# A change to a kernel

A Trainium2 kernel in raw Bass for eight cores. Each change is traced through the code before it is run; then its result is given, and at the end why.

## The inputs

From the reference program:

~~~python
D_MODEL = 1024
BATCH = 16
SEQ = 256
DEPTH = 2
DEC_BATCH = 8
DEC_SEQ = 2048
PAST_LEN = 256
GRID_W = 64
N_CONV_LAYERS = (DEPTH + 1) // 2
N_ATTN_LAYERS = DEPTH // 2
SC_WIDTH = D_MODEL // 2
SC_KERNEL = 3
CF_WIDTH = D_MODEL // 2
CF_KERNEL = 31
GQA_HEADS = 8
GQA_KV_HEADS = 2
GQA_HEAD_DIM = 64
MLA_HEADS = 8
MLA_Q_LORA = 384
MLA_KV_LORA = 256
MLA_NOPE = 64
MLA_ROPE = 32
MLA_V = 64
FFN_HIDDEN = ((8 * D_MODEL // 3 + 255) // 256) * 256
ROPE_THETA = 10000.0
NORM_EPS = 1e-6
Q_BLOCK = 128
N_MOD = 6
CONV_IN = 3 * SC_WIDTH + 2 * CF_WIDTH
CONV_MIX = SC_WIDTH + CF_WIDTH
GQA_Q = GQA_HEADS * GQA_HEAD_DIM
GQA_KV = GQA_KV_HEADS * GQA_HEAD_DIM
ATTN_IN = GQA_Q + 2 * GQA_KV + MLA_Q_LORA + MLA_KV_LORA + MLA_ROPE
ATTN_MIX = GQA_Q + MLA_HEADS * MLA_V
def setup_inputs(seed: int = 0) -> dict:
    key = jax.random.key(seed)
    ks = iter(jax.random.split(key, 40))
    f32 = jnp.float32
    def nrm(shape, scale=1.0):
        return jax.random.normal(next(ks), shape, f32) * scale
    def gain(shape):
        return 1.0 + nrm(shape, 0.05)
    na, nc = N_ATTN_LAYERS, N_CONV_LAYERS
    return {
        "x_prompt": nrm((BATCH, SEQ, D_MODEL)),
        "x_sample": nrm((DEC_BATCH, DEC_SEQ, D_MODEL)),
        "cache_gqa_k": nrm((DEC_BATCH, na, PAST_LEN, GQA_KV_HEADS, GQA_HEAD_DIM)),
        "cache_gqa_v": nrm((DEC_BATCH, na, PAST_LEN, GQA_KV_HEADS, GQA_HEAD_DIM)),
        "cache_mla_ckv": nrm((DEC_BATCH, na, PAST_LEN, MLA_KV_LORA)),
        "cache_mla_krope": nrm((DEC_BATCH, na, PAST_LEN, MLA_ROPE)),
        "c": nrm((DEC_BATCH, D_MODEL)),
        "c_ctx": nrm((D_MODEL,)),
        "ada_w": nrm((DEPTH, D_MODEL, N_MOD * D_MODEL), 0.5 * D_MODEL ** -0.5),
        "ada_b": nrm((DEPTH, N_MOD * D_MODEL), 0.02),
        "norm_pre": gain((DEPTH, 2, D_MODEL)),
        "norm_post": gain((DEPTH, 2, D_MODEL)),
        "conv_w_in": nrm((nc, D_MODEL, CONV_IN), D_MODEL ** -0.5),
        "conv_sc_w": nrm((nc, SC_KERNEL, SC_WIDTH), SC_KERNEL ** -0.5),
        "conv_cf_b_in": nrm((nc, 2 * CF_WIDTH), 0.02),
        "conv_cf_dw_w": nrm((nc, CF_KERNEL, CF_WIDTH), CF_KERNEL ** -0.5),
        "conv_cf_dw_b": nrm((nc, CF_WIDTH), 0.02),
        "conv_cf_ln_g": gain((nc, CF_WIDTH)),
        "conv_cf_ln_b": nrm((nc, CF_WIDTH), 0.02),
        "conv_w_out": nrm((nc, CONV_MIX, D_MODEL), CONV_MIX ** -0.5),
        "conv_b_out": nrm((nc, D_MODEL), 0.02),
        "attn_w_in": nrm((na, D_MODEL, ATTN_IN), D_MODEL ** -0.5),
        "attn_q_norm": gain((na, GQA_HEAD_DIM)),
        "attn_k_norm": gain((na, GQA_HEAD_DIM)),
        "attn_q_a_norm": gain((na, MLA_Q_LORA)),
        "attn_w_q_b": nrm((na, MLA_Q_LORA, MLA_HEADS * (MLA_NOPE + MLA_ROPE)), MLA_Q_LORA ** -0.5),
        "attn_kv_a_norm": gain((na, MLA_KV_LORA)),
        "attn_w_kv_b": nrm((na, MLA_KV_LORA, MLA_HEADS * (MLA_NOPE + MLA_V)), MLA_KV_LORA ** -0.5),
        "attn_w_out": nrm((na, ATTN_MIX, D_MODEL), ATTN_MIX ** -0.5),
        "ffn_w_gate": nrm((DEPTH, D_MODEL, FFN_HIDDEN), D_MODEL ** -0.5),
        "ffn_w_up": nrm((DEPTH, D_MODEL, FFN_HIDDEN), D_MODEL ** -0.5),
        "ffn_w_down": nrm((DEPTH, FFN_HIDDEN, D_MODEL), FFN_HIDDEN ** -0.5),
    }
~~~

## The kernel

This version passes the check below. Parts that the changes do not touch are left out, as marked.

~~~python
import numpy as np
import concourse.bass as bass
import concourse.mybir as mybir
from concourse.bass_utils import run_bass_kernel_spmd
F32 = mybir.dt.float32
BF16 = mybir.dt.bfloat16
AF = mybir.ActivationFunctionType
ALU = mybir.AluOpType
D = 1024
NS = 2048
NP_ = 512
NT = NS + NP_
# ... lines 13 to 16 left out
NK = 256 + NT
# ... lines 18 to 24 left out
LAT_BLOCKS = [b for b in ATT_BLOCKS if b[4] == 0]
CTX_BLOCKS = [b for b in ATT_BLOCKS if b[4] == 1]
CONV_BLOCKS = LAT_BLOCKS + CTX_BLOCKS
# ... lines 28 to 40 left out
        for _i, _b in enumerate(CTX_BLOCKS):
# ... lines 42 to 77 left out
class Sig:
    def __init__(self, nc, name, marks):
        self.h = nc.alloc_semaphore(name)
        self.name = name
        self.n = 0
        self.known = marks.get(name)
        self.mine = {}
    def inc(self, key, by=1):
        self.n += by
        self.mine[key] = self.n
        return self.h, by
# ... lines 89 to 99 stand in the diff
        b = self.ids[at]
        self.i += width
        self.free = []
        for k in range(b, b + width):
            if k in self.book and self.book[k] not in self.free:
                self.free.append(self.book[k])
            self.book[k] = (sig, sig_key)
        self.of[key] = b
# ... lines 108 to 133 stand in the diff
        yield
def build_pass(marks):
    nc = bass.Bass("TRN2", target_bir_lowering=False)
    def din(name, shape):
# ... lines 138 to 144 stand in the diff
    ckrT_d = din("ckrT", [32, 256])
    cols_d = din("cols", [128, NCOL])
# ... lines 147 to 152 left out
    wckv_d = din("wckv", [128, 8, 256])
    wkr_d = din("wkr", [128, 8, 96])
# ... lines 155 to 160 left out
    wdn_d = din("wdn", [2, 8, 128, NHC, 128])
    C64_d = din("C64", [128, NS])
# ... lines 163 to 174 stand in the diff
    def sb(name, shape, dt, at=None):
        n_sb[0] += 1
        n = (int(np.prod(shape[1:])) * size[dt] + 63) // 64 * 64
        o = off[0] if at is None else at
        if at is None:
            off[0] += n
        assert o + n <= ARENA1, (name, o + n)
        return nc.alloc_sbuf_tensor_at("%s_%d" % (name, n_sb[0]), list(shape), dt, offset=o)
    X0 = off[0]
    xblk = [sb("xblk%d" % i, [128, 8, 512], F32) for i in range(2)]
    ident_b = sb("ident_b", [128, 128], BF16)
    ones_b = sb("ones_b", [128, 128], BF16)
# ... lines 187 to 191 left out
    Acoef = sb("Acoef", [128, 2, 2, 8, 2], F32)
# ... lines 193 to 201 stand in the diff
    qrs = sb("qrs", [128, 4, 512], F32, at=T0)
    S0 = off[0]
    sqb = [sb("sqb%d" % i, [128, 4, 512], BF16) for i in range(2)]
# ... lines 205 to 208 left out
    HB = [sb("HB%d" % i, [128, 8, 1280], BF16, at=P0 + i * 20480) for i in range(2)]
    F0 = P0 + 2 * 20480
# ... lines 211 to 218 left out
    o = F0
# ... lines 220 to 226 stand in the diff
    QG = [sb("QG%d" % i, [128, 4, 1280], BF16, at=o + i * 10240) for i in range(2)]
# ... lines 228 to 238 left out
    q0_ = o + NK * 2
# ... lines 240 to 251 stand in the diff
    VM = [sb("VM%d" % i, [128, 22, 192], BF16, at=o + i * 8448) for i in range(2)]; o += 2 * 8448
# ... lines 253 to 260 left out
    def o1(c, grp, lt, n):
# ... lines 262 to 274 stand in the diff
        return Acoef[:, l, s, c, v:v + 1]
    def B_(l, s, c, v):
        return mod[:, l, 3 * s * 8 + c, v:v + 1]
# ... lines 278 to 280 left out
    def sig(name):
        s = Sig(nc, name, marks)
        sigs.append(s)
        return s
# ... lines 285 to 291 left out
    mod_ok = sig("modulation_step")
    x_ld = [sig("x_loaded%d" % i) for i in range(2)]
    x_st = [sig("x_stored%d" % i) for i in range(2)]
    nsq = [sig("out_squared"), sig("x_squared")]
    nsm = sig("norm_summed")
    nrs = sig("norm_rstd")
    nt = sig("norm_scaled")
    nh = sig("norm_modulated")
    ntp = sig("out_scaled")
    nx = sig("x_added")
# ... lines 302 to 324 left out
# ... lines 325 to 331 stand in the diff
    ks = sig("k_stats_summed")
    ka = sig("k_act")
    kd = sig("k_dve")
# ... lines 335 to 358 left out
    jobs = [(("in", b[0]), None, (0, 0), b) for b in CONV_BLOCKS]
# ... lines 360 to 369 stand in the diff
        if sub_layer == (1, 0):
# ... lines 371 to 376 left out
    def pe_prog(pe):
        side = Riders()
# ... lines 379 to 408 stand in the diff
                for kc in range(8):
                    i = pe.matmul(ps[b][:, 2 * j:2 * j + 2], w[:, kc, j * 128:(j + 1) * 128], cs_b[:, kc, :],
                                  start=(kc == 0), stop=(kc == 7))
            i.then_inc(*ada_mm.inc((l, ng)))
            yield from idle(2)
        def wout(l, w, cat):
            for bi, (gt, grp, lt, n, v) in enumerate(ATT_BLOCKS):
# ... lines 416 to 421 left out
                for nch in range(8):
# ... lines 423 to 425 left out
                    for kc in range(8):
# ... lines 427 to 434 stand in the diff
            for gi, blocks in enumerate(FFN_GROUPS):
# ... lines 436 to 442 stand in the diff
                    pe.wait_ge(*wgu_ld[s].at((l, gi, hc)))
                    for (gt, lt, n, v) in blocks:
                        if hc == 0:
                            pe.wait_ge(*nh.at((h_key(l, 1, gt), 7)))
                        for half, who in ((0, "g"), (1, "u")):
# ... lines 448 to 450 left out
                            for kc in range(8):
# ... lines 452 to 458 stand in the diff
                    pe.wait_ge(*wdn_ld[s].at((l, gi, nch)))
                    for (gt, lt, n, v) in blocks:
# ... lines 461 to 469 left out
                        side.tick()
# ... lines 471 to 490 stand in the diff
                    for u in bk.free:
# ... lines 492 to 496 left out
                if ci:
# ... lines 498 to 504 stand in the diff
                b = bk.take(("dw", ci, bi), dwv, (ci, bi))
                for u in bk.free:
# ... lines 507 to 533 left out
        for bi in range(last + 1):
# ... lines 535 to 574 left out
        for bi, (gt, grp, lt, n, v) in enumerate(ATT_BLOCKS):
# ... lines 576 to 582 left out
            for kc in range(8):
# ... lines 584 to 603 stand in the diff
            side.tick(2)
            b = bk.take(("v", gt), kd, ("v", gt))
            for u in bk.free:
                pe.wait_ge(*u[0].at(u[1]))
            for t4 in range(n // 128):
                for kc in range(8):
                    i = pe.matmul(ps[b][:, t4 * 128:(t4 + 1) * 128], h[:, kc, lt + t4 * 128:lt + (t4 + 1) * 128],
# ... lines 611 to 616 stand in the diff
                pe.wait_ge(*u[0].at(u[1]))
            pe.matmul(ps[b][:, :n], blk64_b[:], sqb[0][:, 0, :n], start=True, stop=True).then_inc(*ks.inc(("k", gt)))
            pe.wait_ge(*ka.at(("csq", gt, 1)))
# ... lines 620 to 649 left out
        for bi, (gt, grp, lt, n, v) in enumerate(ATT_BLOCKS):
# ... lines 651 to 751 left out
# ... lines 752 to 759 stand in the diff
        hist = [[], []]
        def norm(no):
# ... lines 762 to 770 stand in the diff
                if no and jobs[no - 1][1 + part] is not None:
                    act.wait_ge(*(nx, nt)[part].at((jobs[no - 1][0], 7)))
                r = nrsb[part][:, :n]
                act.activation(r, ps[bn.of[(key, part)]][:, :n], AF.Ln, bias=epsc[:, 0:1], scale=1.0 / D).then_inc(*nrs.inc((key, part, "ln")))
                act.wait_ge(*nrs.at((key, part, "ln")))
                act.activation(r, r, AF.Exp, scale=-0.5).then_inc(*nrs.inc((key, part, "exp")))
            if sub_layer is not None:
# ... lines 778 to 783 left out
# ... lines 784 to 796 stand in the diff
                if sub_layer is not None:
# ... lines 798 to 810 stand in the diff
        def wout(l, bias):
# ... lines 812 to 818 stand in the diff
                    o = out_chunk((l, 0), nch, grp, lt, n)
                    if bias is None:
# ... lines 821 to 835 stand in the diff
                            act.wait_ge(*hid.at(t_hist[-4]))
                        act.wait_ge(*gum.at(("g", l, hc, gt)))
# ... lines 838 to 844 stand in the diff
                        act.activation(HB[gi][:, nch, lt:lt + n], ps[bk.of[("dn", l, nch, gt)]][:, :n], AF.Copy
                                       ).then_inc(*dnv.inc((l, nch, gt)))
                        side.tick()
# ... lines 848 to 868 stand in the diff
                act.wait_ge(*cin.at(("s", ci, bi)))
                act.activation(tmpf[k % 4][:, :n], ps[bk.of[("s", ci, bi)]][:, :n], AF.Sigmoid, bias=cv("cfbin", 4 + ci), scale=1.0
                               ).then_inc(*cact.inc(("s", ci, bi)))
                if ci:
# ... lines 873 to 879 stand in the diff
                               ).then_inc(*dwv.inc((ci, bi)))
                side.tick()
        side.drain()
# ... lines 883 to 910 left out
        for bi in range(len(CONV_BLOCKS)):
# ... lines 912 to 934 left out
        for bi, (gt, grp, lt, n, v) in enumerate(ATT_BLOCKS):
            if bi == 3:
                side.drain()
            if bi:
# ... lines 939 to 942 left out
                act.wait_ge(*kd.at(("rdone", before)))
                act.wait_ge(*kd.at(("cn", before, 1)))
            act.wait_ge(*km.at(("k", gt)))
            p = ps[bk.of[("k", gt)]][:, :n]
# ... lines 947 to 962 stand in the diff
            act.wait_ge(*ka.at(("kln", gt)))
            act.activation(rsb[0][:, :n], rsb[0][:, :n], AF.Exp, scale=-0.5).then_inc(*ka.inc(("krs", gt)))
# ... lines 965 to 983 left out
        for bi, (gt, grp, lt, n, v) in enumerate(ATT_BLOCKS):
# ... lines 985 to 1029 left out
        for u, (j, kc, (gt, grp, lt, n, v), first, last) in enumerate(UNITS):
# ... lines 1031 to 1039 left out
        side.drain()
    done_at = {LAST_UNIT[j]: (j,) for j in range(len(HEADS))}
# ... lines 1042 to 1062 stand in the diff
                    dve.tensor_tensor(x[:, c, :n], x[:, c, :n], t, ALU.add).then_inc(*nx.inc((key, c)))
                    if c % 2:
# ... lines 1065 to 1089 stand in the diff
                                  colv[:, c0:c0 + 2], ALU.add).then_inc(*mod_ok.inc((l, ng, v)))
            j, s = ng // 4 % 3, ng // 12
            c0 = (l * 2 + s) * 8
            if ng % 4 == 3 and j:
                dve.wait_ge(*mod_ok.at((l, ng, 1)))
                for v in range(2):
                    if j == 1:
                        dve.scalar_tensor_tensor(Acoef[:, l, s, :, v], mod[:, l, (3 * s + 1) * 8:(3 * s + 2) * 8, v], 1.0,
                                                 colv[:, COLS["npre"] + c0:COLS["npre"] + c0 + 8], ALU.add, ALU.mult
                                                 ).then_inc(*mod_ok.inc((l, "A", s, v)))
                    else:
                        dve.tensor_tensor(Gcoef[:, l, s, :, v], mod[:, l, (3 * s + 2) * 8:(3 * s + 3) * 8, v],
                                          colv[:, COLS["npost"] + c0:COLS["npost"] + c0 + 8], ALU.mult
                                          ).then_inc(*mod_ok.inc((l, "G", s, v)))
                dve.wait_ge(*mod_ok.at((l, "A" if j == 1 else "G", s, 1)))
            yield
        def wout(l, bias):
            for (gt, grp, lt, n, v) in ATT_BLOCKS:
                for nch in range(8):
                    if nch % 2:
# ... lines 1110 to 1112 left out
                        if bias is None:
# ... lines 1114 to 1128 stand in the diff
                            dve.wait_ge(*dnm.at((l, 7, FFN_GROUPS[0][-1][0])))
                        dve.wait_ge(*silu.at((l, hc, gt)))
                        dve.wait_ge(*gum.at(("u", l, hc, gt)))
# ... lines 1132 to 1145 stand in the diff
# ... lines 1146 to 1149 left out
        dve.tensor_scalar(ident_b[:], iot[:], 0.0, None, ALU.is_equal).then_inc(*const_ok.inc("all"))
# ... lines 1151 to 1162 stand in the diff
                dve.wait_ge(*dwm.at((ci - 1, last)))
            for j in range(31):
# ... lines 1165 to 1171 stand in the diff
                                         tmpf[k % 4][:, :n], ALU.add, ALU.mult).then_inc(*zg.inc((ci, bi)))
                if ci:
# ... lines 1174 to 1180 stand in the diff
        dve.wait_ge(*dwm.at((3, last)))
# ... lines 1182 to 1207 left out
        for bi in range(last + 1):
# ... lines 1209 to 1233 left out
        for bi, (gt, grp, lt, n, v) in enumerate(ATT_BLOCKS):
# ... lines 1235 to 1247 left out
                dve.tensor_tensor(tmpf[1][:, :n], tmpf[1][:, :n], tmpf[2][:, :n], ALU.add).then_inc(*kd.inc(("kc", gt)))
# ... lines 1249 to 1309 left out
        for bi, (gt, grp, lt, n, v) in enumerate(ATT_BLOCKS):
# ... lines 1311 to 1337 left out
        dve.tensor_copy(epsc[:], epsc[:]).then_inc(*qd.inc("all"))
# ... lines 1339 to 1386 left out
    def pool_prog(pool):
# ... lines 1388 to 1406 left out
        for ng in range(8):
# ... lines 1408 to 1410 left out
        for ng in range(8, 16):
# ... lines 1412 to 1414 left out
        for ng in range(16, 22):
# ... lines 1416 to 1418 left out
        for ng in range(22, 24):
# ... lines 1420 to 1425 left out
        ada1 = [0]
        def ffn(l):
            hist = []
            d_hist = []
            for gi, blocks in enumerate(FFN_GROUPS):
                lastb = blocks[-1][0]
                for hc in range(NHC):
# ... lines 1433 to 1435 left out
                    pool.dma_start(out=wgu[s][:], in_=wgu_d[l, hc]).then_inc(*wgu_ld[s].inc((l, gi, hc), 16))
                    hist.append(("u", l, hc, lastb))
                    if l == 0 and gi == 0:
                        while ada1[0] < 24 and (ada1[0] < 4 or hc >= (2 * ada1[0] + 9) // 3 + 3):
                            ng = ada1[0]
                            ada1[0] += 1
                            if ng >= 4:
                                pool.wait_ge(*ada_mm.at((1, ng - 4)))
                            pool.dma_start(out=awb1[ng % 4][:], in_=ada_w_d[1, ng]).then_inc(*aw1_ld[ng % 4].inc(ng, 16))
                for nch in range(8):
# ... lines 1446 to 1448 left out
                    pool.dma_start(out=wdb[s][:], in_=wdn_d[l, nch]).then_inc(*wdn_ld[s].inc((l, gi, nch), 16))
# ... lines 1450 to 1452 left out
# ... lines 1453 to 1462 stand in the diff
# ... lines 1463 to 1474 left out
        for bi, (gt, grp, lt, n, v) in enumerate(ATT_BLOCKS):
# ... lines 1476 to 1494 left out
        for bi, (gt, grp, lt, n, v) in enumerate(ATT_BLOCKS):
# ... lines 1496 to 1524 left out
    def sp_prog(sp):
        sp.dma_start(out=colv[:], in_=cols_d).then_inc(*c_ld.inc("all", 16))
        def load(no):
            key, sub_layer, after, (gt, grp, lt, n, v) = jobs[no]
            if no >= 2:
                before = jobs[no - 2]
                if before[1] is not None:
                    sp.wait_ge(*x_st[no % 2].at(before[0]))
                if before[2] is not None:
                    sp.wait_ge(*nt.at((before[0], 7)))
            src = x_d if sub_layer in (None, (0, 0)) else x_scr[2 * sub_layer[0] + sub_layer[1] - 1]
# ... lines 1536 to 1547 stand in the diff
            else:
                before = LAT_BLOCKS[LAT_NO[gt] - 1][0]
                sp.wait_ge(*kd.at(("rdone", before)))
# ... lines 1551 to 1567 left out
        for no in range(last_pp - 1):
# ... lines 1569 to 1581 left out
        for gt, cn in ((2048, 0), (2304, 256)):
            sp.wait_ge(*kd.at(("v", gt)))
        sp.dma_start(out=nk_d, in_=kout[:]).then_inc(*o_st.inc("k", 16))
        sp.dma_start(out=nckv_d, in_=ckvo[:]).then_inc(*o_st.inc("c", 16))
        sp.dma_start(out=nv_d, in_=vout[:]).then_inc(*o_st.inc("all", 16))
        for no in (last_pp - 2, last_pp - 1):
# ... lines 1588 to 1591 left out
        for bi, (gt, grp, lt, n, v) in enumerate(ATT_BLOCKS):
# ... lines 1593 to 1600 left out
        for no in range(last_pp, len(jobs) + 2):
# ... lines 1602 to 1620 left out
def kernel(x_prompt, x_sample, cache_gqa_k, cache_gqa_v, cache_mla_ckv, cache_mla_krope, c, c_ctx,
# ... lines 1622 to 1649 left out
    wkvb = kmajor(f(attn_w_kv_b)[0]).reshape(128, 2, 8, 128)
# ... lines 1651 to 1670 left out
# ... lines 1671 to 1677 stand in the diff
        m["cckvT"] = g(cckv[i].T.reshape(2, 128, 256).transpose(1, 0, 2))
        m["ckrT"] = g(ckr[i].T)
        rows["crow"] = f(c)[i].reshape(8, 128)
        m["cols"] = g(np.concatenate([rows[k] for k in COLS], axis=0).T)
# ... lines 1682 to 1688 stand in the diff
    nv = [np.asarray(R[i]["nv"]).transpose(1, 0, 2).reshape(NP_, 128) for i in range(8)]
# ... lines 1690 to 1696 left out
~~~

## The check

Each version is built for the chip and then run in the instruction-level simulator with its race detector on. The run must end, and the outputs must be finite and agree with the reference within bounds. A version can fail by a data race, a semaphore race, a deadlock, NaN or inf, wrong values, a read of memory that it has not written, or a refusal by the build. The simulator fills memory that was never written with NaN and refuses most reads of bytes that still belong to an earlier tile.

## Change 1, to the kernel above

~~~diff
--- before.py
+++ after.py
@@ -89,11 +89,11 @@
     def at(self, key):
         return self.h, (0 if self.known is None else self.known[key])
 class Banks:
-    def __init__(self, ids, book):
+    def __init__(self, ids, book, of):
         self.ids = ids
         self.i = 0
         self.book = book
-        self.of = {}
+        self.of = of
         self.free = []
     def take(self, key, sig, sig_key, width=1):
         at = self.i % len(self.ids)
@@ -108,26 +108,27 @@
         return b
 class Riders:
     def __init__(self):
-        self.queue = []
+        self.queue = ([], [])
         self.live = []
-        self.since = 0
-        self.need = 0
-        self.done = 0
-    def push(self, gen, gap):
-        self.queue.append((gen, gap))
+        self.since = [0, 0]
+        self.need = [0, 0]
+        self.done = [0, 0]
+    def push(self, gen, gap, lane=0):
+        self.queue[lane].append((gen, gap))
     def tick(self, times=1):
         for _ in range(times):
-            if self.queue and self.since >= self.need:
-                gen, self.need = self.queue.pop(0)
-                self.live.append(gen)
-                self.since = 0
-            self.since += 1
-            for gen in list(self.live):
+            for lane in range(2):
+                if self.queue[lane] and self.since[lane] >= self.need[lane]:
+                    gen, self.need[lane] = self.queue[lane].pop(0)
+                    self.live.append((gen, lane))
+                    self.since[lane] = 0
+                self.since[lane] += 1
+            for gen, lane in list(self.live):
                 if next(gen, "end") == "end":
-                    self.live.remove(gen)
-                    self.done += 1
+                    self.live.remove((gen, lane))
+                    self.done[lane] += 1
     def drain(self, upto=None):
-        while (self.queue or self.live) if upto is None else self.done < upto:
+        while (self.queue[0] or self.queue[1] or self.live) if upto is None else self.done[0] < upto:
             self.tick()
 def idle(ticks):
     for _ in range(ticks):
@@ -138,7 +139,7 @@
         return nc.dram_tensor(name, list(shape), F32, kind="ExternalInput").ap()
     def dout(name, shape):
         return nc.dram_tensor(name, list(shape), F32, kind="ExternalOutput").ap()
-    x_d = din("x", [128, 8, NT])
+    x_d = din("x", [128, 8 * NT])
     ckT_d = din("ckT", [128, 2, 256])
     cv_d = din("cv", [128, 2, 2, 64])
     cckvT_d = din("cckvT", [128, 2, 256])
@@ -163,12 +164,14 @@
     S64_d = din("S64", [128, NS])
     C32_d = din("C32", [128, NS])
     S32_d = din("S32", [128, NS])
-    y_d = dout("y", [128, 8, NT])
+    y_d = dout("y", [128, 8 * NT])
     nk_d = dout("nk", [128, NP_])
     nv_d = dout("nv", [128, 4, 128])
     nckv_d = dout("nckv", [128, 2, NP_])
     nkr_d = dout("nkr", [32, NP_])
-    x_scr = nc.dram_tensor("x_scr", [3, 128, 8, NT], F32).ap()
+    x_scr = nc.dram_tensor("x_scr", [3, 128, 8 * NT], F32).ap()
+    def x_block(t, gt, n):
+        return t[:, 8 * gt:8 * (gt + n)].rearrange("p (c n) -> p c n", c=8)
     size = {F32: 4, BF16: 2}
     off = [ARENA0]
     n_sb = [0]
@@ -193,9 +196,8 @@
     Gcoef = sb("Gcoef", [128, 2, 2, 8, 2], F32)
     ntmp = [sb("ntmp%d" % i, [128, 512], F32) for i in range(4)]
     NSW0 = off[0]
-    nsqA = [sb("nsqA%d" % i, [128, 2, 512], BF16) for i in range(2)]
-    nsqB = [sb("nsqB%d" % i, [128, 2, 512], BF16) for i in range(2)]
-    tpost = [sb("tpost%d" % i, [128, 512], F32) for i in range(2)]
+    nsqA = [sb("nsqA%d" % i, [128, 2, 512], BF16) for i in range(4)]
+    nsqB = [sb("nsqB%d" % i, [128, 2, 512], BF16) for i in range(4)]
     nrsb = [sb("nrs%d" % i, [128, 512], F32) for i in range(2)]
     T0 = off[0]
     tmpf = [sb("tmpf%d" % i, [128, 512], F32) for i in range(4)]
@@ -220,7 +222,7 @@
     actb = sb("actb", [128, NHC, 1280], BF16, at=o); o += 56320
     wdb = [sb("wdb%d" % i, [128, NHC, 128], BF16, at=o + i * 5632) for i in range(2)]; o += 2 * 5632
     wgu = [sb("wgu%d" % i, [128, 8, 256], BF16, at=o + i * 4096) for i in range(3)]; o += 3 * 4096
-    awb1 = [sb("awbx%d" % i, [128, 8, 256], BF16, at=(o, S0)[i // 2] + i % 2 * 4096) for i in range(4)]
+    awb1 = [sb("awbx%d" % i, [128, 8, 256], BF16, at=S0 + i * 4096 if i < 3 else o) for i in range(4)]
     o = P0
     QM = HB
     o += 2 * 20480
@@ -240,12 +242,12 @@
     wq = sb("wq_s", [128, 8, 512], BF16, at=q0_)
     wqa = sb("wqa_s", [128, 8, 384], BF16, at=q0_ + 8192)
     o += 4 * NK * 2
-    wckv = sb("wckv_s", [128, 8, 256], BF16, at=o)
-    wkvb = sb("wkvb_s", [128, 2, 1024], BF16, at=o); o += 4096
+    wckv = sb("wckv_s", [128, 8, 256], BF16, at=F0 + 16384)
     wk = sb("wk_s", [128, 8, 128], BF16, at=q0_ + 14336)
     wv = sb("wv_s", [128, 8, 128], BF16, at=S0 + 6144)
-    wkr = sb("wkr_s", [128, 8, 96], BF16, at=F0 + 16384)
+    wkr = sb("wkr_s", [128, 8, 96], BF16, at=q0_ + 16384)
     wqb = sb("wqb_s", [128, 3, 768], BF16, at=NSW0 + 4096)
+    wkvb = sb("wkvb_s", [128, 2, 1024], BF16, at=NSW0 + 4096 + 4608)
     rpb = sb("rpb", [128, 2, 512], BF16, at=S0 + 10240)
     nsw = [sb("nsw%d" % i, [128, 512], F32, at=NSW0 + i * 2048) for i in range(2)]
     o = X0
@@ -262,13 +264,15 @@
         return QM[grp][:, 2 * c + 1, lt:lt + n] if c < 4 else oKG[grp][:, c - 4, lt:lt + n]
     psum = nc.alloc_psum_tensor("psum", [128, 8, 512], F32)
     ps = [psum[:, i, :] for i in range(8)]
-    book = {}
-    bk = Banks(range(6), book)
-    bq = Banks(range(8), book)
-    bs = Banks(range(4), book)
-    bv = Banks((4, 5, 6), book)
-    bp = Banks((7,), book)
-    bn = Banks((6, 7), book)
+    book, of = {}, {}
+    bk = Banks(range(6), book, of)
+    bq = Banks(range(8), book, of)
+    bs = Banks(range(4), book, of)
+    bv = Banks((4, 5, 6), book, of)
+    bp = Banks((7,), book, of)
+    bn = Banks((6, 7), book, of)
+    bn1 = Banks((7,), book, of)
+    ba = Banks((6,), book, of)
     def cv(name, i=0):
         return colv[:, COLS[name] + i:COLS[name] + i + 1]
     def A_(l, s, c, v):
@@ -325,7 +329,7 @@
     dnm = sig("down_summed")
     dnv = sig("down_evacuated")
     kw_ld = sig("k_weights_loaded")
-    krw_ld = sig("k_rope_weights_loaded")
+    cw_ld = sig("c_weights_loaded")
     cst_ld = sig("cache_loaded")
     rk_ld = sig("k_rope_loaded")
     km = sig("k_projected")
@@ -360,10 +364,23 @@
     for sub_layer, after in (((0, 0), (0, 1)), ((0, 1), (1, 0)), ((1, 0), (1, 1)), ((1, 1), None)):
         jobs += [((sub_layer, b[0]), sub_layer, after, b) for b in ATT_BLOCKS]
     job_no = {j[0]: i for i, j in enumerate(jobs)}
-    POST_GAP = 8
-    LAST_GAP = 17
-    N_BEFORE = (8 + 6 + 16 + 6, 8 + 6 + 16 + 6 + 6 + 24 + 6)
+    GAP = {}
+    for _k in jobs:
+        _s, _b = _k[1], _k[3]
+        if _s is None:
+            GAP[_k[0]] = 5
+        elif _s[1] == 0:
+            GAP[_k[0]] = 24 if _b[0] == 2048 else 8 if _b[1] == 0 else 12
+        elif _s == (0, 1):
+            GAP[_k[0]] = 8 if _b[1] else 12
+        else:
+            GAP[_k[0]] = 4 if _b[1] else 12
+    N_BEFORE = (6 + 6, 6 + 6 + 6 + 6)
     n_in = len(CONV_BLOCKS)
+    def gap(no):
+        return GAP[jobs[no][0]]
+    def norm_bank(no):
+        return bn1 if jobs[no][1] == (0, 0) and jobs[no][3][1] else bn
     def h_key(l, s, gt):
         return {(0, 0): "in", (0, 1): (0, 0), (1, 0): (0, 1), (1, 1): (1, 0)}[l, s], gt
     def out_pair(sub_layer, c, grp, lt, n):
@@ -379,30 +396,31 @@
         sq_i = [0, 0]
         def norm(no):
             key, sub_layer, after, (gt, grp, lt, n, v) = jobs[no]
-            for part in (0, 1):
-                if (sub_layer, after)[part] is None:
-                    continue
-                buf = (nsqA, nsqB)[part]
-                yield
+            def sums(part):
+                bank = norm_bank(no)
+                b = bank.take((key, part), nrs, (key, part, "ln"))
+                for u in bank.free:
+                    pe.wait_ge(*u[0].at(u[1]))
                 for c in range(0, 8, 2):
-                    if c == 0:
-                        b = bn.take((key, part), nrs, (key, part, "ln"))
-                        for u in bn.free:
-                            pe.wait_ge(*u[0].at(u[1]))
                     pe.wait_ge(*nsq[part].at((key, c)))
+                    buf = (nsqA, nsqB)[part][sq_i[part] % 4]
+                    sq_i[part] += 1
                     for i in range(2):
-                        m = pe.matmul(ps[b][:, :n], ones_b[:], buf[sq_i[part] % 2][:, i, :n], start=(c + i == 0), stop=(c + i == 7))
+                        m = pe.matmul(ps[b][:, :n], ones_b[:], buf[:, i, :n], start=(c + i == 0), stop=(c + i == 7))
                     m.then_inc(*nsm.inc((key, part, c)))
-                    sq_i[part] += 1
-                    yield
-                if part == 0:
-                    yield from idle(2 if after else 5)
-                else:
-                    yield from idle(5)
+            yield from idle(5)
+            if sub_layer is not None:
+                sums(0)
+                if after is None:
+                    yield from idle(7)
+                    return
+                yield from idle(9)
+            sums(1)
+            yield from idle(8)
         def ada(l, ng):
             w, ld = (awb0[ng % 5], aw_ld[ng % 5]) if l == 0 else (awb1[ng % 4], aw1_ld[ng % 4])
-            b = bn.take(("ada", l, ng), mod_ok, (l, ng, 1))
-            for u in bn.free:
+            b = ba.take(("ada", l, ng), mod_ok, (l, ng, 1))
+            for u in ba.free:
                 pe.wait_ge(*u[0].at(u[1]))
             pe.wait_ge(*ld.at(ng))
             for j in range(2):
@@ -427,8 +445,8 @@
                         i = pe.matmul(ps[b][:, :n], w[:, kc, nch * 128:(nch + 1) * 128], cat(kc, gt, grp, lt, n),
                                       start=(kc == 0), stop=(kc == 7))
                     i.then_inc(*wom.inc((l, gt, nch)))
-                    side.tick(2)
-                side.push(norm(job_no[((l, 0), gt)]), LAST_GAP if gt == 2304 else POST_GAP)
+                    side.tick()
+                side.push(norm(job_no[((l, 0), gt)]), gap(job_no[((l, 0), gt)]))
         def ffn(l):
             wi = 0
             di = 0
@@ -436,7 +454,7 @@
                 side.drain(first_job(l, gi) + 3)
                 if l == 0 and gi == 0:
                     for ng in range(24):
-                        side.push(ada(1, ng), 2)
+                        side.push(ada(1, ng), 2, 1)
                 for hc in range(NHC):
                     s = wi % 3
                     wi += 1
@@ -452,7 +470,7 @@
                                 i = pe.matmul(ps[b][:, :n], wgu[s][:, kc, half * 128:(half + 1) * 128],
                                               HB[gi][:, kc, lt:lt + n], start=(kc == 0), stop=(kc == 7))
                             i.then_inc(*gum.inc((who, l, hc, gt)))
-                        side.tick(ffn_ticks(l, gi, hc))
+                        side.tick()
                 for nch in range(8):
                     s = di % 2
                     di += 1
@@ -471,20 +489,20 @@
                 if l == 0 and gi == 0:
                     side.drain()
                 for (gt, lt, n, v) in blocks:
-                    side.push(norm(job_no[((l, 1), gt)]), POST_GAP)
+                    side.push(norm(job_no[((l, 1), gt)]), gap(job_no[((l, 1), gt)]))
         pe.wait_ge(*cs_ok.at("ctx"))
         for ng in range(8):
-            side.push(ada(0, ng), 1)
+            side.push(ada(0, ng), 2, 1)
         side.drain()
         pe.wait_ge(*const_ok.at("all"))
         for no in range(n_in):
-            side.push(norm(no), 5)
+            side.push(norm(no), gap(no))
         last = len(CONV_BLOCKS) - 1
         for ci in range(4):
             pe.wait_ge(*wst_ld[ci % 2].at(ci))
             for bi, (gt, grp, lt, n, v) in enumerate(CONV_BLOCKS):
                 if ci == 0:
-                    side.drain(8 + bi + 1)
+                    side.drain(bi + 1)
                     pe.wait_ge(*nh.at((h_key(0, 0, gt), 7)))
                 for half, who in ((0, "a"), (1, "s")):
                     b = bk.take((who, ci, bi), zg, (ci, bi))
@@ -498,7 +516,7 @@
                     side.tick()
             if ci == 0:
                 for ng in range(8, 24):
-                    side.push(ada(0, ng), 2)
+                    side.push(ada(0, ng), 2, 1)
             pe.wait_ge(*dgs.at(("dw", ci)))
             for bi, (gt, grp, lt, n, v) in enumerate(CONV_BLOCKS):
                 pe.wait_ge(*zg.at((ci, min(bi + 1, last))))
@@ -584,20 +602,9 @@
                 i = pe.matmul(ps[b][:, :n], wk[:, kc, :], h[:, kc, lt:lt + n], start=(kc == 0), stop=(kc == 7))
             i.then_inc(*km.inc(("k", gt)))
             side.tick(2)
-            for cc in range(2):
-                b = bk.take(("c", gt, cc), kd, ("cn", gt, cc))
-                for u in bk.free:
-                    pe.wait_ge(*u[0].at(u[1]))
-                for kc in range(8):
-                    i = pe.matmul(ps[b][:, :n], wckv[:, kc, cc * 128:(cc + 1) * 128], h[:, kc, lt:lt + n],
-                                  start=(kc == 0), stop=(kc == 7))
-                i.then_inc(*km.inc(("c", gt, cc)))
-                side.tick(2)
             b = bk.take(("kr", gt), ka, ("krf", gt))
             for u in bk.free:
                 pe.wait_ge(*u[0].at(u[1]))
-            if bi == 0:
-                pe.wait_ge(*krw_ld.at("all"))
             for kc in range(8):
                 i = pe.matmul(ps[b][0:96, :n], wkr[:, kc, :], h[:, kc, lt:lt + n], start=(kc == 0), stop=(kc == 7))
             i.then_inc(*km.inc(("kr", gt)))
@@ -611,6 +618,17 @@
                                   wv[:, kc, :], start=(kc == 0), stop=(kc == 7))
             i.then_inc(*km.inc(("v", gt)))
             side.tick(2)
+            if bi == 0:
+                pe.wait_ge(*cw_ld.at("all"))
+            for cc in range(2):
+                b = bk.take(("c", gt, cc), kd, ("cn", gt, cc))
+                for u in bk.free:
+                    pe.wait_ge(*u[0].at(u[1]))
+                for kc in range(8):
+                    i = pe.matmul(ps[b][:, :n], wckv[:, kc, cc * 128:(cc + 1) * 128], h[:, kc, lt:lt + n],
+                                  start=(kc == 0), stop=(kc == 7))
+                i.then_inc(*km.inc(("c", gt, cc)))
+                side.tick(2)
             pe.wait_ge(*ka.at(("ksq", gt)))
             b = bk.take(("kst", gt), ka, ("kln", gt))
             for u in bk.free:
@@ -752,8 +770,6 @@
         side.drain()
     def first_job(l, gi):
         return N_BEFORE[l] + 3 * gi
-    def ffn_ticks(l, gi, hc):
-        return 2 if l == 1 and gi == 0 and hc < 8 else 1
     def act_prog(act):
         side = Riders()
         sq_i = [0, 0]
@@ -762,9 +778,9 @@
             key, sub_layer, after, (gt, grp, lt, n, v) = jobs[no]
             def squares(part, c, src):
                 h = hist[part]
-                if len(h) >= 2:
-                    act.wait_ge(*nsm.at(h[-2]))
-                act.activation((nsqA, nsqB)[part][len(h) % 2][:, :, :n], src, AF.Square).then_inc(*nsq[part].inc((key, c)))
+                if len(h) >= 4:
+                    act.wait_ge(*nsm.at(h[-4]))
+                act.activation((nsqA, nsqB)[part][len(h) % 4][:, :, :n], src, AF.Square).then_inc(*nsq[part].inc((key, c)))
                 h.append((key, part, c))
             def rstd(part):
                 act.wait_ge(*nsm.at((key, part, 6)))
@@ -784,13 +800,12 @@
                 for c in range(0, 8, 2):
                     squares(0, c, out_pair(sub_layer, c, grp, lt, n))
                     yield
-                yield
+                yield from idle(2)
                 rstd(0)
-                yield
                 if after is None:
-                    yield from idle(4)
+                    yield from idle(6)
                     return
-                yield
+                yield from idle(3)
             else:
                 act.wait_ge(*x_ld[no % 2].at(key))
             for c in range(0, 8, 2):
@@ -798,13 +813,13 @@
                     act.wait_ge(*nx.at((key, c + 1)))
                 squares(1, c, xblk[no % 2][:, c:c + 2, :n])
                 yield
-            yield
+            yield from idle(2)
             rstd(1)
-            yield
+            yield from idle(3)
             l, s = after
             for c in range(8):
                 act.wait_ge(*nt.at((key, c)))
-                act.activation(HB[grp][:, c, lt:lt + n], ntmp[c % 4][:, :n], AF.Identity, bias=B_(l, s, c, v), scale=1.0
+                act.activation(HB[grp][:, c, lt:lt + n], ntmp[(8 * no + c) % 3][:, :n], AF.Identity, bias=B_(l, s, c, v), scale=1.0
                                ).then_inc(*nh.inc((key, c)))
                 if c % 2:
                     yield
@@ -812,7 +827,7 @@
             for (gt, grp, lt, n, v) in ATT_BLOCKS:
                 for nch in range(8):
                     if nch % 2:
-                        side.tick(2)
+                        side.tick()
                         continue
                     act.wait_ge(*wom.at((l, gt, nch)))
                     p = ps[bk.of[("wo", l, gt, nch)]][:, :n]
@@ -821,15 +836,15 @@
                         act.activation(o, p, AF.Copy).then_inc(*wov.inc((l, gt, nch)))
                     else:
                         act.activation(o, p, AF.Identity, bias=cv(bias, nch), scale=1.0).then_inc(*wov.inc((l, gt, nch)))
-                    side.tick(2)
-                side.push(norm(job_no[((l, 0), gt)]), LAST_GAP if gt == 2304 else POST_GAP)
+                    side.tick()
+                side.push(norm(job_no[((l, 0), gt)]), gap(job_no[((l, 0), gt)]))
         def ffn(l):
             t_hist = []
             for gi, blocks in enumerate(FFN_GROUPS):
                 side.drain(first_job(l, gi) + 3)
                 if l == 0 and gi == 0:
                     for ng in range(24):
-                        side.push(idle(2), 2)
+                        side.push(idle(2), 2, 1)
                 for hc in range(NHC):
                     for (gt, lt, n, v) in blocks:
                         if len(t_hist) >= 4:
@@ -838,7 +853,7 @@
                         act.activation(tmpf[len(t_hist) % 4][:, :n], ps[bk.of[("g", l, hc, gt)]][:, :n], AF.Silu
                                        ).then_inc(*silu.inc((l, hc, gt)))
                         t_hist.append((l, hc, gt))
-                        side.tick(ffn_ticks(l, gi, hc))
+                        side.tick()
                 for nch in range(8):
                     for (gt, lt, n, v) in blocks:
                         act.wait_ge(*dnm.at((l, nch, gt)))
@@ -848,21 +863,21 @@
                 if l == 0 and gi == 0:
                     side.drain()
                 for (gt, lt, n, v) in blocks:
-                    side.push(norm(job_no[((l, 1), gt)]), POST_GAP)
+                    side.push(norm(job_no[((l, 1), gt)]), gap(job_no[((l, 1), gt)]))
         act.wait_ge(*c_ld.at("all"))
         act.activation(cs_b[:, :, 0], colv[:, COLS["crow"]:COLS["crow"] + 8], AF.Silu).then_inc(*cs_ok.inc("lat"))
         act.activation(cs_b[:, :, 1], colv[:, COLS["cctx"]:COLS["cctx"] + 8], AF.Silu).then_inc(*cs_ok.inc("ctx"))
         for ng in range(8):
-            side.push(idle(2), 1)
+            side.push(idle(2), 2, 1)
         side.drain()
         act.wait_ge(*const_ok.at("all"))
         for no in range(n_in):
-            side.push(norm(no), 5)
+            side.push(norm(no), gap(no))
         last = len(CONV_BLOCKS) - 1
         for ci in range(4):
             for bi, (gt, grp, lt, n, v) in enumerate(CONV_BLOCKS):
                 if ci == 0:
-                    side.drain(8 + bi + 1)
+                    side.drain(bi + 1)
                 k = ci * 6 + bi
                 if k >= 4:
                     act.wait_ge(*zg.at(((k - 4) // 6, (k - 4) % 6)))
@@ -873,7 +888,7 @@
                     side.tick()
             if ci == 0:
                 for ng in range(8, 24):
-                    side.push(idle(2), 2)
+                    side.push(idle(2), 2, 1)
             for bi, (gt, grp, lt, n, v) in enumerate(CONV_BLOCKS):
                 act.wait_ge(*dwm.at((ci, bi)))
                 act.activation(cat0[:, 4 + ci, gt:gt + n], ps[bk.of[("dw", ci, bi)]][:, :n], AF.Identity, bias=cv("dwb", ci), scale=1.0
@@ -947,16 +962,16 @@
             act.activation(sqb[0][:, 0, :n], p, AF.Square).then_inc(*ka.inc(("ksq", gt)))
             act.activation(tmpf[0][:, :n], p, AF.Copy, scale=cv("kn")).then_inc(*ka.inc(("kf", gt)))
             side.tick(2)
-            for cc in range(2):
-                act.wait_ge(*km.at(("c", gt, cc)))
-                act.activation(sqb[0][:, 1 + cc, :n], ps[bk.of[("c", gt, cc)]][:, :n], AF.Square).then_inc(*ka.inc(("csq", gt, cc)))
-                side.tick(2)
             act.wait_ge(*km.at(("kr", gt)))
             r0 = gt - NS if v else 0
             if gt == 1024:
                 act.wait_ge(*okr_st.at(2048))
             act.activation(krf[64:96, r0:r0 + n], ps[bk.of[("kr", gt)]][64:96, :n], AF.Copy).then_inc(*ka.inc(("krf", gt)))
             side.tick(4)
+            for cc in range(2):
+                act.wait_ge(*km.at(("c", gt, cc)))
+                act.activation(sqb[0][:, 1 + cc, :n], ps[bk.of[("c", gt, cc)]][:, :n], AF.Square).then_inc(*ka.inc(("csq", gt, cc)))
+                side.tick(2)
             act.wait_ge(*ks.at(("k", gt)))
             act.activation(rsb[0][:, :n], ps[bk.of[("kst", gt)]][:, :n], AF.Ln, bias=epsc[:, 0:1], scale=1.0 / 64
                            ).then_inc(*ka.inc(("kln", gt)))
@@ -1042,21 +1057,20 @@
     def dve_prog(dve):
         side = Riders()
         pre_hist = []
-        post_no = [0]
+        post_hist = []
         def norm(no):
             key, sub_layer, after, (gt, grp, lt, n, v) = jobs[no]
             x = xblk[no % 2]
             if sub_layer is not None:
                 l, s = sub_layer
-                yield from idle(6)
+                yield from idle(8)
                 dve.wait_ge(*nrs.at((key, 0, "exp")))
                 dve.wait_ge(*x_ld[no % 2].at(key))
                 for c in range(8):
-                    t = tpost[post_no[0] % 2][:, :n]
-                    post_no[0] += 1
-                    if post_no[0] > 2:
-                        dve.wait_ge(*nx.at(post_before[-2]))
-                    post_before.append((key, c))
+                    t = ntmp[3][:, :n]
+                    if post_hist:
+                        dve.wait_ge(*nx.at(post_hist[-1]))
+                    post_hist.append((key, c))
                     dve.scalar_tensor_tensor(t, out_chunk(sub_layer, c, grp, lt, n), G_(l, s, c, v), nrsb[0][:, :n],
                                              ALU.mult, ALU.mult).then_inc(*ntp.inc((key, c)))
                     dve.wait_ge(*ntp.at((key, c)))
@@ -1065,25 +1079,26 @@
                         yield
                 if after is None:
                     return
-                yield from idle(3)
+                yield from idle(5)
             else:
-                yield from idle(6)
+                yield from idle(8)
             l, s = after
             dve.wait_ge(*nrs.at((key, 1, "exp")))
             dve.wait_ge(*mod_ok.at((l, "A", s, 1)))
             for c in range(8):
-                if len(pre_hist) >= 4:
-                    dve.wait_ge(*nh.at(pre_hist[-4]))
+                if len(pre_hist) >= 3:
+                    dve.wait_ge(*nh.at(pre_hist[-3]))
+                t = ntmp[len(pre_hist) % 3][:, :n]
                 pre_hist.append((key, c))
-                dve.scalar_tensor_tensor(ntmp[c % 4][:, :n], x[:, c, :n], A_(l, s, c, v), nrsb[1][:, :n],
+                dve.scalar_tensor_tensor(t, x[:, c, :n], A_(l, s, c, v), nrsb[1][:, :n],
                                          ALU.mult, ALU.mult).then_inc(*nt.inc((key, c)))
                 if c % 2:
                     yield
-        post_before = []
+            yield
         def ada(l, ng):
             yield
             dve.wait_ge(*ada_mm.at((l, ng)))
-            b = ps[bn.of[("ada", l, ng)]]
+            b = ps[of[("ada", l, ng)]]
             c0 = COLS["ada_b%d" % l] + 2 * ng
             for v in range(2):
                 dve.tensor_tensor(mod[:, l, 2 * ng:2 * ng + 2, v], b[:, 0:4].rearrange("p (j v) -> p j v", v=2)[:, :, v],
@@ -1114,15 +1129,15 @@
                             dve.tensor_copy(o, p).then_inc(*wod.inc((l, gt, nch)))
                         else:
                             dve.tensor_scalar(o, p, cv(bias, nch), None, ALU.add).then_inc(*wod.inc((l, gt, nch)))
-                    side.tick(2)
-                side.push(norm(job_no[((l, 0), gt)]), LAST_GAP if gt == 2304 else POST_GAP)
+                    side.tick()
+                side.push(norm(job_no[((l, 0), gt)]), gap(job_no[((l, 0), gt)]))
         def ffn(l):
             t_i = 0
             for gi, blocks in enumerate(FFN_GROUPS):
                 side.drain(first_job(l, gi) + 3)
                 if l == 0 and gi == 0:
                     for ng in range(24):
-                        side.push(ada(1, ng), 2)
+                        side.push(ada(1, ng), 2, 1)
                 for hc in range(NHC):
                     for (gt, lt, n, v) in blocks:
                         if gi == 1 and hc == 0:
@@ -1132,14 +1147,14 @@
                         dve.tensor_tensor(actb[:, hc, lt:lt + n], ps[bk.of[("u", l, hc, gt)]][:, :n], tmpf[t_i % 4][:, :n], ALU.mult
                                           ).then_inc(*hid.inc((l, hc, gt)))
                         t_i += 1
-                        side.tick(ffn_ticks(l, gi, hc))
+                        side.tick()
                 for nch in range(8):
                     for (gt, lt, n, v) in blocks:
                         side.tick()
                 if l == 0 and gi == 0:
                     side.drain()
                 for (gt, lt, n, v) in blocks:
-                    side.push(norm(job_no[((l, 1), gt)]), POST_GAP)
+                    side.push(norm(job_no[((l, 1), gt)]), gap(job_no[((l, 1), gt)]))
         dve.memset(ones_b[:], 1.0).then_inc(*const_ok.inc("ones"))
         dve.memset(blk64_b[:], 0.0).then_inc(*const_ok.inc("blk0"))
         dve.wait_ge(*const_ok.at("blk0"))
@@ -1151,12 +1166,12 @@
         dve.memset(zpad[:], 0.0).then_inc(*pad0.inc("z"))
         dve.wait_ge(*c_ld.at("all"))
         for ng in range(8):
-            side.push(ada(0, ng), 1)
+            side.push(ada(0, ng), 2, 1)
         side.drain()
         dve.wait_ge(*pad0.at("z"))
         dve.wait_ge(*const_ok.at("all"))
         for no in range(n_in):
-            side.push(norm(no), 5)
+            side.push(norm(no), gap(no))
         last = len(CONV_BLOCKS) - 1
         for ci in range(4):
             if ci:
@@ -1165,7 +1180,7 @@
                 dve.tensor_scalar(dg[:, j, :], ident_b[:], cv("dww", j * 4 + ci), None, ALU.mult).then_inc(*dgs.inc(("dw", ci)))
             for bi, (gt, grp, lt, n, v) in enumerate(CONV_BLOCKS):
                 if ci == 0:
-                    side.drain(8 + bi + 1)
+                    side.drain(bi + 1)
                 k = ci * 6 + bi
                 dve.wait_ge(*cact.at(("s", ci, bi)))
                 dve.scalar_tensor_tensor(zpad[:, PADS31[bi]:PADS31[bi] + n], ps[bk.of[("a", ci, bi)]][:, :n], cv("cfbin", ci),
@@ -1174,7 +1189,7 @@
                     side.tick()
             if ci == 0:
                 for ng in range(8, 24):
-                    side.push(ada(0, ng), 2)
+                    side.push(ada(0, ng), 2, 1)
             for bi in range(last + 1):
                 side.tick()
         side.drain()
@@ -1453,10 +1468,10 @@
         ffn(0)
         pool.wait_ge(*ada_mm.at((1, 23)))
         pool.dma_start(out=wk[:], in_=wk_d).then_inc(*kw_ld.inc("k", 16))
-        pool.dma_start(out=wckv[:], in_=wckv_d).then_inc(*kw_ld.inc("c", 16))
+        pool.dma_start(out=wkr[:], in_=wkr_d).then_inc(*kw_ld.inc("r", 16))
         pool.dma_start(out=wv[:], in_=wv_d).then_inc(*kw_ld.inc("all", 16))
         pool.wait_ge(*dnm.at((0, 7, 2304)))
-        pool.dma_start(out=wkr[:], in_=wkr_d).then_inc(*krw_ld.inc("all", 16))
+        pool.dma_start(out=wckv[:], in_=wckv_d).then_inc(*cw_ld.inc("all", 16))
         pool.memset(KG[64:128, 0, :], 0.0).then_inc(*vm1.inc("z0"))
         pool.memset(KG[64:128, 2, :], 0.0).then_inc(*vm1.inc("z2"))
         pool.memset(KG[0:64, 1, :], 0.0).then_inc(*vm1.inc("z1"))
@@ -1536,12 +1551,12 @@
             if sub_layer not in (None, (0, 0)):
                 at = job_no[(((0, 0), (0, 1), (1, 0))[2 * sub_layer[0] + sub_layer[1] - 1], gt)]
                 sp.wait_ge(*x_st[at % 2].at(jobs[at][0]))
-            sp.dma_start(out=xblk[no % 2][:, :, :n], in_=src[:, :, gt:gt + n]).then_inc(*x_ld[no % 2].inc(key, 16))
+            sp.dma_start(out=xblk[no % 2][:, :, :n], in_=x_block(src, gt, n)).then_inc(*x_ld[no % 2].inc(key, 16))
         def store(no):
             key, sub_layer, after, (gt, grp, lt, n, v) = jobs[no]
             dst = y_d if after is None else x_scr[2 * sub_layer[0] + sub_layer[1]]
             sp.wait_ge(*nx.at((key, 7)))
-            sp.dma_start(out=dst[:, :, gt:gt + n], in_=xblk[no % 2][:, :, :n]).then_inc(*x_st[no % 2].inc(key, 16))
+            sp.dma_start(out=x_block(dst, gt, n), in_=xblk[no % 2][:, :, :n]).then_inc(*x_st[no % 2].inc(key, 16))
         def rope_k(gt):
             if gt == 0:
                 sp.wait_ge(*dnm.at((0, 7, 2304)))
@@ -1671,7 +1686,8 @@
     for i in range(8):
         m = dict(shared)
         x = np.concatenate([xs[i], xp[2 * i:2 * i + 2].reshape(NP_, D)], axis=0)
-        m["x"] = g(x.reshape(NT, 8, 128).transpose(2, 1, 0))
+        x = x.reshape(NT, 8, 128).transpose(2, 1, 0)
+        m["x"] = g(np.concatenate([x[:, :, b[0]:b[0] + b[3]].reshape(128, -1) for b in CONV_BLOCKS], axis=1))
         ckT = ck[i].transpose(2, 1, 0)
         m["ckT"] = g(np.concatenate([ckT, ckT], axis=0))
         m["cv"] = g(cvv[i].transpose(1, 0, 2, 3))
@@ -1682,7 +1698,8 @@
         in_maps.append(m)
     res = run_bass_kernel_spmd(nc, in_maps, core_ids=list(range(8)))
     R = res.results
-    y = [np.asarray(R[i]["y"]).transpose(2, 1, 0).reshape(NT, D) for i in range(8)]
+    y = [np.concatenate([np.asarray(R[i]["y"])[:, 8 * b[0]:8 * (b[0] + b[3])].reshape(128, 8, b[3]).transpose(2, 1, 0).reshape(b[3], D)
+                         for b in CONV_BLOCKS], axis=0) for i in range(8)]
     y_prompt = np.concatenate([y[i][NS:].reshape(2, 256, D) for i in range(8)], axis=0)
     y_sample = np.stack([y[i][:NS] for i in range(8)], axis=0)
     nk = [np.asarray(R[i]["nk"]).T for i in range(8)]
~~~

### Trace

1. The diff in order.
- `Banks`: all share one `of`.
- `Riders`: two lanes, each with its own `since`, `need`, `done`. `drain(upto)` counts lane 0.
- `x_d`, `y_d` and each of the three parts of `x_scr`: flat [128, 8*NT], viewed by `x_block`; host packing follows.
- `nsqA`/`nsqB`: 2 to 4 buffers each; `tpost` removed.
- `awb1`, `wckv`, `wkr`, `wkvb` move.
- New `bn1` (bank 7) and `ba` (bank 6).
- `krw_ld` becomes `cw_ld`; `wkr` loads earlier, `wckv` later.
- `GAP` per job; `N_BEFORE` is (12, 24).
- PE norm: one burst of sums per part. ACT and DVE norms get new idles. `ntmp[0..2]` serve the pre step, `ntmp[3]` the post step.
- Key/value loop: PE and ACT do "kr" (PE also "v") before "c".
- `side.tick(2)` in `wout` and `ffn_ticks` become single ticks.

2. Layout of x. Host: `x[:, :, b[0]:b[0] + b[3]].reshape(128, -1)` puts a block at column 8*gt if CONV_BLOCKS ascends in gt. That list is latent blocks, then 2048 and 2304. The view `"p (c n) -> p c n"` matches, and the inverse for `y` gives (n, 8, 128). Consistent.

3. Space. NSW0 to T0 was 4096+4096+4096+4096 = 16384 bytes and becomes 8192+8192+4096 = 20480, so later offsets rise by 4096. With actb 56320, wdb 11264 and wgu 12288, awb1 began at F0+79872 and ended at F0+88064; now only `awb1[3]` lies there, ending at F0+83968. That end does not rise. The `wckv`/`wkvb` tail of 4096 bytes is gone too.

4. Moved weights. `wkr` is at q0_+16384, where `wk` (q0_+14336, 2048 bytes) ends; it loads after `pool.wait_ge(*ada_mm.at((1, 23)))`. `wckv` at F0+16384 lies in actb's range and loads after `dnm.at((0, 7, 2304))`, the last down matmul of that layer; PE waits `cw_ld` before its first use. The wait that guards the load of `wkvb` into former `nsqB` bytes is in left-out lines.

5. Rider counts. Does `N_BEFORE` still fit? The old sum 8+6+16+6 drops the ada counts 8 and 16 and leaves 6+6; the old second sum also drops 24 and leaves four sixes. With ada in lane 1, the counts agree. Input norms on all three engines: PE yields on t1 to t13, as do ACT and DVE, and all end on t14. With a post step all end on t23, without a pre step on t13. Tick alignment is sound.

6. Buffer indices. ACT reads `ntmp[(8 * no + c) % 3]`; DVE writes `ntmp[len(pre_hist) % 3]`. Only the last jobs lack `after`, so both indices agree. `nsq` counts are four per job per part on PE and ACT.

7. Input norms, tick by tick, in the first drain of `ci == 0`, `side.drain(bi + 1)` with bi = 0. `GAP` is 5 for these. Job 0 is popped in tick 1, leaving since = 1. In tick 6 since is 5, so job 1 starts; job 2 starts in tick 11. None of these ticks has main work between it and the next.

ACT, job 0:
- t1 to t4: squares 0, 2, 4, 6.
- t5, t6: idle.
- t7: `rstd(1)`, then `idle(3)` yields in t7, t8, t9.
- t10: nh 0, 1. t11: nh 2, 3. t12: nh 4, 5. t13: nh 6, 7.

DVE, job 0: `idle(8)` yields t1 to t8.
- t9: nt 0, 1. t10: nt 2, 3. t11: nt 4, 5. t12: nt 6, 7.

PE: sums at t6, after ACT's t4. That part flows.

8. Does the three-buffer rotation hold inside job 0? At c = 7, `pre_hist` holds c = 0 to 6, so `dve.wait_ge(*nh.at(pre_hist[-3]))` waits for nh of c = 4, the last reader of `ntmp[1]`. ACT issues that in its tick 12. Alone this is fine: ACT t12 needs nt 4, 5 from DVE t11.

9. What does job 2 ask of ACT in tick 11? Live order is job 0, job 1, job 2. Job 0 issues nh 2, 3. Job 1 is at its own t6, an idle. Job 2 is at t1, where `sub_layer` is None: `act.wait_ge(*x_ld[no % 2].at(key))`, that is `x_ld[0]` for job 2. No yield precedes this wait on that branch.

Who raises it? SP's `load(2)` reuses `xblk[0]` of job 0. With no >= 2, `before = jobs[0]`; `before[1]` is None, `before[2]` is (0, 0), so `sp.wait_ge(*nt.at((before[0], 7)))` runs before the DMA. Hence the load needs nt 7 of job 0.

DVE issues nt 7 only after nh 4 of job 0 (step 8). ACT issues nh 4 in tick 12, behind the wait in which it sits in tick 11. The Trainium skill gives ScalarE and VectorE strict FIFO queues and each engine its own instruction stream, so ACT cannot pass that wait.

The cycle: ACT (`x_ld[0]`, job 2) → SP (nt 7, job 0) → DVE (nh 4, job 0) → ACT.

10. Might another path break it? The nh increment for this key comes only from that ACT line. `x_ld` comes from `load`, and the needed value is that of job 2's key, beyond job 0's. The passing version did not meet this: its ACT issued nh from t7 to t10, all before job 2's t1 in tick 11, with the same gap of 5. Its DVE used four buffers and waited on nh 3 for c = 7. The later start of nh (t10) against the unchanged gap creates the cycle; with four buffers the nt 7 wait would have been on nh 3, already issued in t11.

11. Remaining places, briefly. `ba` on bank 6 runs beside group 1 norms held to bank 7, and ada reuses its bank after DVE's `mod_ok` one tick earlier. Gaps of 24 after block 2048 exceed the 23-tick norm. In the key/value loop PE's ticks (2+2+2+2+2) match ACT's (2+4+2+2). None is reached before step 9.

12. Weighing: the cycle of step 9 depends on no timing, since it is fixed by program order on ACT, DVE and SP, and it lies in the first norms, before any matmul of the first convolution. The unseen wait on `wkvb` could at most be a later fault. The forecast is that the run stops with ACT, SP and DVE waiting on each other.

Verdict before the run: it deadlocks (chance of passing: 4 in 100).

### Result

The version deadlocked.

~~~text
DeadlockException: Deadlock detected!
simulate(): machine quiescent with 5 timeline(s) still parked — deadlock:
  Core 0: SP waits for DVE, DVE waits for ACT, ACT waits for SP.
  Core 0: SP is stuck at I-26179 (EventSemaphore, just before kernel.py:1554): norm_scaled (Sem123) is 7 and must be >= 8. DVE I-21863 (TensorScalarPtr, kernel.py:1093) would add 1, but comes 1 instruction after I-21862, where DVE is stuck; 184 more instructions would add to it.
  Core 0: DVE is stuck at I-21862 (EventSemaphore, just before kernel.py:1093): norm_modulated (Sem124) is 4 and must be >= 5. ACT I-16928 (Activation, kernel.py:822) would add 1, but comes 4 instructions after I-16924, where ACT is stuck; 187 more instructions would add to it.
  Core 0: ACT is stuck at I-16924 (EventSemaphore, just before kernel.py:783): x_loaded0 (Sem115) is 16 and must be >= 32. SP I-26180 (DMACopy, kernel.py:1554) would add 16, but comes 1 instruction after I-26179, where SP is stuck; 13 more instructions would add to it.
  Core 0: PL is stuck at I-25669 (EventSemaphore, just before kernel.py:1421): ada_chunk_multiplied (Sem113) is 8 and must be >= 9. PE I-537 (Matmult, kernel.py:428) would add 1, but comes 211 instructions after I-326, where PE is stuck; 39 more instructions would add to it.
  Core 0: PE is stuck at I-326 (EventSemaphore, just before kernel.py:512): norm_modulated (Sem124) is 4 and must be >= 8. ACT I-16928 (Activation, kernel.py:822) would add 1, but comes 4 instructions after I-16924, where ACT is stuck; 187 more instructions would add to it.
~~~

## Trying a fix

Step 9 of the trace already found this fault. ACT holds at x_loaded0, 16 of 32, for job 2; SP holds at norm_scaled, 7 of 8, for job 0; DVE holds at norm_modulated, 4 of 5, for job 0. The unchanged gap of 5 under a later modulation sets it off.

~~~diff
--- before.py
+++ after.py
@@ -369,5 +369,5 @@
         _s, _b = _k[1], _k[3]
         if _s is None:
-            GAP[_k[0]] = 5
+            GAP[_k[0]] = 6
         elif _s[1] == 0:
             GAP[_k[0]] = 24 if _b[0] == 2048 else 8 if _b[1] == 0 else 12
~~~

With a gap of 6, job 2 starts in tick 13. ACT issues nh 4 of job 0 in tick 12, so DVE can issue nt 7 and SP can load job 2. Each later input job repeats this, since all three engines shift alike. Job counts, buffers and `N_BEFORE` are untouched. The risk is a fault behind this one, in the moved weights or in left-out lines; the printed gaps of the later norms hold by the same count. Chance of passing: 77 in 100.

The patched version deadlocked.

~~~text
DeadlockException: Deadlock detected!
simulate(): machine quiescent with 5 timeline(s) still parked — deadlock:
  Core 0: PE waits for PL, PL waits for PE.
  Core 0: PE is stuck at I-3517 (EventSemaphore, just before kernel.py:428): ada1_w_loaded0 (Sem109) is 16 and must be >= 32. PL I-25726 (DMACopy, kernel.py:1459) would add 16, but comes 7 instructions after I-25719, where PL is stuck; 4 more instructions would add to it.
  Core 0: PL is stuck at I-25719 (EventSemaphore, just before kernel.py:1451): gate_up_summed (Sem152) is 18 and must be >= 24. PE I-3543 (Matmult, kernel.py:470) would add 1, but comes 26 instructions after I-3517, where PE is stuck; 509 more instructions would add to it.
[cut]
~~~

### A second try, on top of the first

The first cause was right and that fault is gone; this one lay behind it. PE waits for ada1_w_loaded0 at 32, the load of (1, 4); PL waits for gate_up_summed at 24. With 6 counts per `hc`, that is u of hc = 3, so Pool is at hc = 6. Lane 1 no longer queues behind the norms, so ada(1, ng) starts at FFN tick 2 * ng + 1: ng = 4 in tick 9, after count 18. Pool issues that load only at `(2 * 4 + 9) // 3 + 3`, hc = 8. The line `side.push(ada(1, ng), 2, 1)` set it off. Pool at hc likely waits for u of hc - 3, so the load's hc must be at most 2 * ng // 3 + 2. Moving Pool's schedule keeps the separate lane.

~~~diff
--- before.py
+++ after.py
@@ -1452,5 +1452,5 @@
                     hist.append(("u", l, hc, lastb))
                     if l == 0 and gi == 0:
-                        while ada1[0] < 24 and (ada1[0] < 4 or hc >= (2 * ada1[0] + 9) // 3 + 3):
+                        while ada1[0] < 24 and (ada1[0] < 4 or hc >= (2 * ada1[0] + 1) // 3):
                             ng = ada1[0]
                             ada1[0] += 1
~~~

From ng = 4 on the load of ng now comes at hc = (2 * ng + 1) // 3, within the bound for every ng, and ng = 4 at hc = 3. Its wait for `ada_mm` of ng - 4 falls on a matmul in hc (2 * ng - 8) // 3, three before the load's hc, so it cannot starve the gate and up weights. The last load is at hc = 15, below 22. The remaining risk is a race or deadlock further on, in moved buffers or left-out lines. Chance of passing: 72 in 100.

The patched version passed the check.

The run confirms that both deadlocks are gone; it was not run on a chip. The patch cures them, giving up one tick of closeness between input norms. No run tested the pacing without the new gap. The line in which Pool waits for u of hc - 3 is left out, but the first try's message bears the wait out: it asks for 24, which is u of hc = 3, and puts the load of ng = 4 seven instructions on, which is where it falls in hc = 8 if Pool stands at hc = 6. "at most 2 * ng // 3 + 2" suffices but is not necessary: tick 9 follows count 18, so ng = 4 could load at hc = 5, not only 4.

## Why change 1 failed

The deciding rule, from the code and the skill's strict FIFO queues, is that a rider's wait blocks every later instruction of its engine. A load wait may therefore not be issued ahead of instructions that the load itself needs. What protected these lines before was the early modulation: ACT had finished `nh` by tick 10, and `pre_hist[-4]` asked for one count less. A chip would hang too.

The second deadlock follows the same rule across PE and Pool: a load has to be issued before the loader's first wait for work that its consumer does only after using it. In the passing kernel one queue held `ada(1, ng)` behind the remaining norms and the gap of 17 after the last of them, so the `+ 9` pacing came early enough. Lane 1 removed that delay and left the pacing.

The trace in hindsight. One remark of step 11 does not hold: it says that none of its places is reached before step 9, but the first eight `ada(0, ng)` jobs already reuse bank 6 in the `side.drain()` ahead of the input norms. The verdict does not rest on it. Step 9 decided the case, with step 8's count of the three buffers and step 10's comparison with the passing kernel, and all three hold.

Step 4's doubt about `wkvb` rested on left-out lines; the patched version passed without altering it. Step 11 did not test the pacing of `ada1` against lane 1, which starts the 24 modulation jobs from the group's first tick, one every two ticks. The first try's run stopped there, and the patched version alters that line.

To carry over. When riders on in-order engines get a new length, fewer buffers or a queue of their own, recompute the start gap and the pacing of their loads: run the ticks until a later job reuses the first job's buffer, and check that its load wait is not issued ahead of instructions that the load needs. On the loading engine, check that no wait ahead of a load asks for work that the consumer issues only behind its wait for that load.
